# A change to a kernel

A Trainium2 kernel in Tile. Each change is traced through the code before it is run; then its result is given, and at the end why.

## The inputs

From the reference program:

~~~python
D_MODEL = 2048
BATCH = 1
SEQ = 512
DEPTH = 1
MIX_WIDTH = D_MODEL
ATTN_HEADS = 8
HEAD_DIM = 128
ATTN_WIDTH = ATTN_HEADS * HEAD_DIM
LRU_HEADS = 8
LRU_WIDTH = MIX_WIDTH - ATTN_WIDTH
LRU_BLOCK = LRU_WIDTH // LRU_HEADS
CONV_WIDTH = 4
LRU_C = 8.0
D_FF = 4 * D_MODEL
Q_BLOCK = 128
N_MOD = 6
IN_COLS = 3 * ATTN_WIDTH + 2 * LRU_WIDTH
EPS = 1e-6
kernel_name = "hymba_stickbreak_rglru_sqrelu_adaln"
_drawn_inputs = setup_inputs
def setup_inputs(seed: int = 0) -> dict:
    key = jax.random.key(seed)
    ks = jax.random.split(key, 24)
    f32 = jnp.float32
    nrm = lambda k, shape, s: jax.random.normal(k, shape, f32) * s
    u = jax.random.uniform(ks[11], (DEPTH, LRU_WIDTH), f32, 0.9, 0.999)
    a_base = u ** (1.0 / LRU_C)
    lru_lambda = jnp.log(a_base) - jnp.log1p(-a_base)
    return {
        "x": nrm(ks[0], (BATCH, SEQ, D_MODEL), 1.0),
        "c": nrm(ks[1], (BATCH, D_MODEL), 1.0),
        "w_ada": nrm(ks[2], (DEPTH, D_MODEL, N_MOD * D_MODEL), 0.5 * D_MODEL ** -0.5),
        "b_ada": nrm(ks[3], (DEPTH, N_MOD * D_MODEL), 0.02),
        "g_norm_mix": 1.0 + nrm(ks[4], (DEPTH, D_MODEL), 0.02),
        "w_in": nrm(ks[5], (DEPTH, D_MODEL, IN_COLS), D_MODEL ** -0.5),
        "w_conv": nrm(ks[6], (DEPTH, CONV_WIDTH, LRU_WIDTH), CONV_WIDTH ** -0.5),
        "b_conv": nrm(ks[7], (DEPTH, LRU_WIDTH), 0.02),
        "w_rg_a": nrm(ks[8], (DEPTH, LRU_HEADS, LRU_BLOCK, LRU_BLOCK), LRU_BLOCK ** -0.5),
        "b_rg_a": nrm(ks[9], (DEPTH, LRU_WIDTH), 0.02),
        "w_rg_x": nrm(ks[10], (DEPTH, LRU_HEADS, LRU_BLOCK, LRU_BLOCK), LRU_BLOCK ** -0.5),
        "b_rg_x": nrm(ks[12], (DEPTH, LRU_WIDTH), 0.02),
        "lru_lambda": lru_lambda,
        "g_attn_out": 1.0 + nrm(ks[13], (DEPTH, ATTN_WIDTH), 0.02),
        "g_lru_out": 1.0 + nrm(ks[14], (DEPTH, LRU_WIDTH), 0.02),
        "w_out": nrm(ks[15], (DEPTH, MIX_WIDTH, D_MODEL), MIX_WIDTH ** -0.5),
        "g_norm_mlp": 1.0 + nrm(ks[16], (DEPTH, D_MODEL), 0.02),
        "w_mlp_in": nrm(ks[17], (DEPTH, D_MODEL, D_FF), D_MODEL ** -0.5),
        "w_mlp_out": nrm(ks[18], (DEPTH, D_FF, D_MODEL), D_FF ** -0.5),
        "g_norm_final": 1.0 + nrm(ks[19], (D_MODEL,), 0.02),
    }
def setup_inputs(seed=0):
    import zlib
    import numpy as np
    out = dict(_drawn_inputs(seed))
    spreads = {}
    factors = {'g_norm_mix': 8.0,
     'b_conv': 4.353,
     'b_rg_a': 37.388,
     'b_rg_x': 30.725,
     'g_attn_out': 105.027,
     'g_lru_out': 111.875,
     'g_norm_mlp': 17.925,
     'g_norm_final': 24.5}
    for name, (base, spread) in spreads.items():
        noise = np.random.default_rng([zlib.crc32(name.encode()), seed]).standard_normal(out[name].shape)
        drawn = base * np.exp(spread * noise) if base else spread * noise
        out[name] = __import__('jax').numpy.asarray(drawn.astype(out[name].dtype))
    for name, factor in factors.items():
        out[name] = (out[name] * factor).astype(out[name].dtype)
    return out
~~~

## The kernel

This version passes the check below. Parts that the changes do not touch are left out, as marked.

~~~python
import itertools
import math
from contextlib import ExitStack
import concourse.bass as bass
import concourse.tile as tile
from concourse import bass_isa
from concourse import mybir
from concourse._compat import with_exitstack
F32 = mybir.dt.float32
F32R = mybir.dt.float32r
AF = mybir.ActivationFunctionType
ALU = mybir.AluOpType
PSUM = bass.MemoryType.PSUM
P = 128
S = 512
D = 2048
NK = D // P
HEADS = 8
AW = 1024
DFF = 8192
EPS = 1e-6
QSCALE = 128.0 ** -0.5
C_BADA = 0
C_GMIX = 96
C_GMLP = 112
C_GFIN = 128
C_GATT = 144
C_GLRU = 152
C_CONV = 160
C_BCONV = 192
C_BRA = 200
C_BRX = 208
C_LAM = 216
NPK = 224
SH1, SC1, GT1, SH2, SC2, GT2 = range(6)
URGENT = 150
EVAC = 88
PAD, SHIFT = 8, 16
BUFS = {"cb": 2, "a": 64, "ga": 2, "n": 5}
COLS = {
# ... lines 41 to 43 left out
STAGES = {
# ... lines 45 to 49 left out
BANKS = ["mm"] * 4 + ["z"] * 3 + ["o"]
BANKS2 = ["o"] + ["z"] * 3 + ["mm"] * 4
PBUFS = {"mm": 4, "z": 3, "o": 1}
# ... lines 53 to 66 left out
):
    nc = tc.nc
    sp = ctx.enter_context(tc.tile_pool(name="sp", bufs=1))
    region = {}
    pools, split_tag = {}, itertools.cycle(["w4"] * 4 + ["w5"])
    def stage(name):
        side, tags = STAGES[name]
        for tag in [t for t, (_, _, s) in pools.items() if s == side]:
            del pools[tag]
        region[side].close()
        pool = region[side].enter_context(tc.tile_pool(name=name, bufs=1, reuse_waits="tile", side=side))
        for tag, bufs in tags.items():
            pools[tag] = pool, bufs, side
            new(tag)
    pp = ctx.enter_context(tc.tile_pool(name="pp", bufs=1, space=PSUM))
    dp = ctx.enter_context(tc.tile_pool(name="dp", bufs=1, space=bass.MemoryType.DRAM))
    count = [0]
    def T(tag, dt=F32, cols=None):
        return new(next(split_tag) if tag == "w4" else tag, dt, cols)
    def new(tag, dt=F32, cols=None):
        count[0] += 1
        pool, bufs = (sp, BUFS[tag]) if tag in BUFS else pools[tag][:2]
        return pool.tile([P, cols or COLS[tag]], dt, tag=tag, name=f"{tag}_{count[0]}", bufs=bufs)
    def bank(tag):
        count[0] += 1
        return pp.tile([P, S], F32, tag=tag, name=f"ps_{tag}_{count[0]}", bufs=PBUFS[tag])
    def const(cols, name, dt=F32):
        return sp.tile([P, cols], dt, tag=name, name=name)
    act = nc.scalar.activation
    stt = nc.vector.scalar_tensor_tensor
    tt = nc.vector.tensor_tensor
    mm = nc.tensor.matmul
    def f32(ap):
        return ap.bitcast(F32)
    def low(out, full, high):
        tt(out=out, in0=full, in1=f32(high), op=ALU.subtract)
    def split(full, tag):
        h = T(tag, F32R)
        act(h, full, AF.Copy)
        lo = T(tag, F32R)
        low(lo, full, h)
        return h, lo
    vec = const(NPK, "vec")
    ones, ntri, nones_r = const(P, "ones"), const(P, "ntri", F32R), const(P, "nones_r", F32R)
    top = ctx.enter_context(tc.tile_pool(name="top", bufs=1, side="right"))
    cmask, eps, gm2 = const(P, "cmask"), const(1, "eps"), const(NK, "gm2")
    nspl, spe, shb = const(HEADS, "nspl"), const(HEADS, "spe"), const(2 * HEADS, "shb")
    mods, gm1, spl = (top.tile([P, n], F32, tag=t, name=t) for n, t in ((96, "mods"), (NK, "gm1"), (HEADS, "spl")))
# ... lines 115 to 123 left out
    def col(base, j):
        return vec[:, base + j : base + j + 1]
# ... lines 126 to 149 left out
    def later(ins):
        return tc.keep_in_program_order(ins)
    def mod(m, j):
        return mods[:, m * NK + j : m * NK + j + 1]
    class Rows:
        def __init__(self, *ms):
            self.todo = [(m * NK + j, q) for m in ms for j in range(NK) for q in range(2)]
            self.tiles = {}
        def load(self, n, tags):
            queue = nc.sync if tags is MID else nc.sync if tags is LATE else nc.sync
            for _ in range(n):
                if self.todo and tags:
                    i, q = self.todo.pop(0)
                    t = T(next(tags))[:, :1024]
                    later(queue.dma_start(t, w_adaT[i * P : (i + 1) * P, q * 1024 : (q + 1) * 1024]))
                    self.tiles[i, q] = t
# ... lines 166 to 186 left out
    MID = itertools.cycle(["x"])
    LATE = itertools.cycle(["x", "tt"])
    tags2 = [MID]
    def weights(src, tag=None, urgent=URGENT, pin=False):
        n = src.shape[-1] if len(src.shape) == 2 else src.shape[1] * src.shape[2]
        with tc.high_priority(offset=urgent):
# ... lines 193 to 205 left out
    class Half:
        def __init__(self, ap, tok):
            self.ap, self.tok = ap, tok
        def __getitem__(self, at):
            assert at[1] == self.tok
            return self.ap
    def mm3(out, wh, wl, ah, al, start, stop, pin=False, **kw):
        first = mm(out, wh, ah, start=start, stop=False, **kw)
        if pin:
            later(first)
        mm(out, wh, al, start=False, stop=False, **kw)
        mm(out, wl, ah, start=False, stop=stop, **kw)
    def blk(o):
        return slice(o * P, (o + 1) * P)
    class Lane:
        def __init__(self):
            self.queue, self.wait = [], 0.0
        def add(self, *gens):
            self.queue += gens
        def next(self):
            if not self.queue:
                return False
            try:
                self.wait += next(self.queue[0]) or 0.0
            except StopIteration:
                self.queue.pop(0)
            return True
        def run(self, dt):
            self.wait -= dt
            while self.wait <= 1e-6 and self.next():
                pass
            if not self.queue:
                self.wait = max(self.wait, 0.0)
        def drain(self):
            while self.next():
                pass
            self.wait = 0.0
    bg, bgl, bg2 = Lane(), Lane(), Lane()
    def tick(dt=1.0):
        for lane in (bg, bgl, bg2):
            lane.run(dt)
    def ending(load, step, ks, done, dt=0.5):
        w = [load(k) for k in ks]
        for o in range(4):
            for k, w_ in zip(ks, w):
                step(k, w_, [o])
            done(o)
            tick(dt)
    def group(banks, ks, src, operand, done, begun=(0, None)):
        def step(k, w, os=range(4)):
            for o in os:
                mm3(banks[o], w[0][:, blk(o)], w[1][:, blk(o)], *operand(k), k == ks[0], k == ks[-1])
        for i, k in enumerate(ks[:-2]):
            if i == begun[0] and begun[1]:
                begun[1]()
            step(k, weights(src(k)))
            tick()
        ending(lambda k: weights(src(k)), step, ks[-2:], done)
    def rnorm(*args):
        return list(rnorm_steps(*args))[1]
    def rnorm_steps(accs, n, ptag, tok=slice(0, S), r=None):
        m = T("n")[:, tok]
        if ptag is None:
# ... lines 269 to 284 left out
        tt(out=m, in0=m, in1=r, op=ALU.mult)
        stt(out=m, in0=m, scalar=-0.5, in1=r, op0=ALU.mult, op1=ALU.mult)
        stt(out=r, in0=m, scalar=1.5, in1=r, op0=ALU.add, op1=ALU.mult)
        yield r_
    def add_square(acc, src, tmp, first):
        if first:
            act(acc, src, AF.Square)
        else:
            act(tmp, src, AF.Square)
            tt(out=acc, in0=acc, in1=tmp, op=ALU.add)
    XR, XG = 3 * AW, 4 * AW
    acc = T("n")
    xs, xhl, hT = {}, {}, {}
    def load_x(k):
        xs[k] = T("a")
        with tc.high_priority(offset=XPRI):
            ins = nc.sync.dma_start(xs[k], xT[blk(k), :])
            if k == 0:
                later(ins)
        add_square(acc, xs[k], T("n"), k == 0)
    def prep1(k, tags):
        rows.row(SC1, k, tags)
        g = gm1[:, k : k + 1]
        stt(out=g, in0=mod(SC1, k), scalar=1.0, in1=col(C_GMIX, k), op0=ALU.add, op1=ALU.mult)
        h, lo = T("a", F32R), T("a", F32R)
        act(h, xs[k], AF.Copy, scale=g)
        stt(out=lo, in0=xs[k], scalar=g, in1=f32(h), op0=ALU.mult, op1=ALU.subtract)
        xhl[k] = h, lo
    def prep2(k):
        rows.row(SH1, k, EARLY)
        t = xs[k]
        stt(out=t, in0=t, scalar=gm1[:, k : k + 1], in1=r1, op0=ALU.mult, op1=ALU.mult)
        h, lo = T("a", F32R), T("a", F32R)
        act(h, t, AF.Identity, bias=mod(SH1, k))
        stt(out=lo, in0=t, scalar=mod(SH1, k), in1=f32(h), op0=ALU.add, op1=ALU.subtract)
        hT[k] = (h, lo)
    def copy(i, out, src):
        if i % 2:
            act(out, src, AF.Copy)
        else:
            nc.vector.tensor_copy(out, src)
    AHEAD, XPRI = 3, 42
    def weights1(k, halves=(0, 1)):
        return [weights(w_in[blk(k), XR + i * 512 : XR + (i + 1) * 512], tag="a", urgent=min(k * 28, URGENT), pin=True) for i in halves]
    RPRI = 250
    EARLY = itertools.cycle(["x", "tt"] * 3 + ["x"])
# ... lines 331 to 370 left out
    def src_v(k, h0, n):
        return w_in[blk(k), 2 * AW + h0 * P : 2 * AW + (h0 + n) * P]
    def qk_evac(bs, h0, os=range(4)):
        for b in os:
            h, lo = T("a", F32R), T("a", F32R)
            s = QSCALE if b < 2 else 1.0
            with tc.high_priority(offset=EVAC):
                act(h, bs[b], AF.Copy, scale=s)
                stt(out=lo, in0=bs[b], scalar=s, in1=f32(h), op0=ALU.mult, op1=ALU.subtract)
            qk[(b // 2, h0 + b % 2)] = (h, lo)
    def v_mm(bs, w, k, os=range(4)):
        (ah, al), (wh, wl) = hT[k], w
        for b in os:
            mm(bs[b], ah[:, blk(b)], wh, start=k == 0, stop=False)
            mm(bs[b], al[:, blk(b)], wh, start=False, stop=False)
            mm(bs[b], ah[:, blk(b)], wl, start=False, stop=k == NK - 1)
    v_tiles = {}
    def v_evac(bs, h0, os=range(4)):
# ... lines 389 to 411 left out
    def qk_group(h0, begun=(0, None)):
        bs = [bank("mm") for _ in range(4)]
        group(bs, range(NK), lambda k: src_qk[blk(k), :, h0 * P : (h0 + 2) * P], lambda k: hT[k], lambda o: qk_evac(bs, h0, [o]), begun)
    def v_group(h0):
        bs = [bank("mm") for _ in range(4)]
        load, step = lambda k: weights(src_v(k, h0, 4)), lambda k, w, os: v_mm(bs, w, k, os)
        for k in range(NK - 2):
            step(k, load(k), range(4))
            tick()
        ending(load, step, range(NK - 2, NK), lambda o: v_evac(bs, h0, [o]))
# ... lines 422 to 431 left out
        tt(out=spl, in0=spl, in1=e, op=ALU.add)
# ... lines 433 to 453 left out
        tt(out=t, in0=t, in1=r1, op=ALU.mult)
# ... lines 455 to 478 left out
        tt(out=y, in0=pi, in1=y, op=ALU.mult)
        yield 0.5
    def scans(os):
# ... lines 482 to 492 left out
        for i, o in enumerate(os):
            act(m[i], m[i], AF.Sqrt)
        for i, o in enumerate(os):
            y = conv_y[o]
            tt(out=y, in0=m[i], in1=y, op=ALU.mult)
# ... lines 498 to 500 left out
    def lru_out(o0):
        for o in range(o0, o0 + 4):
            act(xg_t[o], xg_t[o], AF.Gelu_apprx_tanh)
        yield 1.0
        for o in range(o0, o0 + 4):
            g = xg_t[o]
            tt(out=g, in0=conv_y[o], in1=g, op=ALU.mult)
            add_square(acc_l, g, T("n"), o == 0)
            yield 1.0
    acc_a = T("n")
    AT = {0: (0, 0), 1: (1, 0), 3: (1, 384), 2: (2, 0)}
    TB = [(0, 512), (512, 512), (1024, 256)]
    def cols(j, t0):
        b, off = AT[j]
        return slice(off + t0 - P * j, off + S - P * j)
    def tcols(j, t0):
        b, off = AT[j]
        return slice(TB[b][0] + off + t0 - P * j, TB[b][0] + off + S - P * j)
    def scores(hd):
        (qh, ql), (kh, kl) = qk[(0, hd)], qk[(1, hd)]
        zb = [bank("z") for _ in range(3)]
        for j in (0, 1, 3, 2):
            out = zb[AT[j][0]][:, cols(j, P * j)]
            mm3(
                out, kh[:, blk(j)], kl[:, blk(j)], qh[:, P * j :], ql[:, P * j :], j != 3, False, pin=j == 0,
                skip_group_check=True,
            )
        e = T("tt")
        for b, v in ((0, slice(0, P)), (1, slice(0, P)), (1, slice(384, S)), (2, slice(0, P))):
            tt(out=zb[b][:, v], in0=zb[b][:, v], in1=cmask, op=ALU.add)
        for b, (o, n) in enumerate(TB):
            act(e[:, o : o + n], zb[b][:, :n], AF.Abs)
        act(e, e, AF.Exp, scale=-1.0)
        act(e, e, AF.Ln, bias=1.0)
        for b, (o, n) in enumerate(TB):
            stt(out=e[:, o : o + n], in0=zb[b][:, :n], scalar=0.0, in1=e[:, o : o + n], op0=ALU.max, op1=ALU.add)
        nh, nl = T("tt", F32R), T("tt", F32R)
        with tc.high_priority(offset=EVAC):
            act(nh, e, AF.Copy)
            low(nl, e, nh)
        return zb, nh, nl
    def shares(zb, nh, nl):
        pin = True
        for part in (nh, nl):
            for j, i in ((j, i) for j in (0, 1, 3, 2) for i in range(j, 4)):
                st = ntri if i == j else nones_r
                ins = mm(
                    zb[AT[j][0]][:, cols(j, P * i)], st, part[:, tcols(i, P * i)], start=False,
                    stop=i == 3 and part is nl, skip_group_check=True,
                )
                if pin:
                    later(ins)
                pin = False
        w = T("tt")
        for b, (o, n) in enumerate(TB):
            act(w[:, o : o + n], zb[b][:, :n], AF.Exp)
        wh, wl = T("tt", F32R), T("tt", F32R)
        act(wh, w, AF.Copy)
        low(wl, w, wh)
        return w, wh, wl
    def values(hd, w, wh, wl):
        ob = bank("o")
        for j in range(4):
            vh, vl = vt[(hd, j)]
            c = tcols(j, P * j)
            mm3(ob[:, P * j :], vh, vl, wh[:, c], wl[:, c], j == 0, j == 3, pin=j == 0)
        o = T("a")
        act(o, ob, AF.Copy)
        add_square(acc_a, o, w[:, :S], hd == 0)
        o_t.append(o)
# ... lines 571 to 585 left out
    def adas(m):
        for j in range(NK):
            if tags2[0] is MID:
                rows2.row(m, j, MID)
                yield pace[0]
            else:
                for q in range(2):
                    rows2.row(m, j, LATE, q)
                    yield pace[0] / 2
        ready.add(m)
    pace = [3.2]
    def ensure(m):
        while m not in ready:
            assert bg2.next()
    mixed = {}
    def mix(k, src, gcol, r):
        stt(out=src, in0=src, scalar=gcol, in1=r, op0=ALU.mult, op1=ALU.mult)
        mixed[k] = split(src, "a")
    def attn_mix():
        r_a = rnorm([acc_a], AW, None)
        yield 2.0
        for o in range(HEADS):
            mix(o, o_t[o], col(C_GATT, o), r_a)
            yield 1.6
    def lru_mix():
        r_l = rnorm([acc_l], AW, None)
        yield 0.93
        for o in range(HEADS):
            mix(HEADS + o, xg_t[o], col(C_GLRU, o), r_l)
            yield 0.42
    def xg_group(o0, tags):
        bs = [bank(t) for t in tags]
        def evac(b):
            t = T("a")
            copy(b, t, bs[b])
            xg_t[o0 + b] = t
        group(bs, range(NK), lambda k: w_in[blk(k), XG + o0 * P : XG + (o0 + 4) * P], lambda k: hT[k], evac)
    bgl.add(lru_shift(), *[conv(o) for o in range(4)])
    bg.add(pair(0))
    qk_group(2)
    bg.drain()
    bg.add(pair(2))
    bg2.add(adas(GT1), adas(SC2), adas(SH2))
    v_group(4)
    bg.drain()
    pace[0] = 1.6
    def recurrence():
        pace[0] = 3.2
        bgl.add(*[gates(o) for o in range(4)], scans(range(4)), *[conv(o) for o in range(4, 8)])
    qk_group(4, (8, recurrence))
    bg.add(pair(4))
    qk_group(6, (8, lambda: bgl.add(*[gates(o) for o in range(4, 8)], scans(range(4, 8)))))
    bg.drain()
    bg.add(pair(6))
    xg_group(0, BANKS[:4])
    bg.drain()
    bgl.drain()
    bg.add(attn_mix())
    bgl.add(lru_out(0))
    tags2[0] = LATE
    rows2.load(5, LATE)
    xg_group(4, BANKS[4:])
    bg.drain()
    bgl.add(lru_out(4))
    bgl.add(lru_mix())
    x1 = {}
    acc1 = T("n")
    ALL = slice(0, S)
    def product(bs, src, operand, ks, tok, first=None, last=None, held=None, keep=None, each=None, part=None, urgent=URGENT):
        first = ks[0] if first is None else first
        last = ks[-1] if last is None else last
        w = {}
        def chunk(bs, k, os=range(4)):
            (wh, wl), (ah, al) = w[k], operand(k)
            for o in os:
                mm3(
                    bs[o][:, tok], wh[:, blk(o)], wl[:, blk(o)], ah[:, tok], al[:, tok], k == first, k == last,
                    skip_group_check=True,
                )
        for k in ks:
            if held is not None and k in held:
                wh, wl = held[k]
            else:
                wh, wl = weights(src(k), keep and keep.get(k), urgent)
                if keep and k in keep:
                    held[k] = (wh, wl)
            w[k] = wh, wl
            if each is None:
                chunk(bs, k)
                tick()
        if each is not None:
            for o in range(len(bs)):
                for i, k in enumerate(ks):
                    part(o, i)
                    chunk(bs, k, [o])
                    tick(0.25)
                each(o)
    def out_src(g):
        return lambda k: w_out[blk(k), g * 512 : (g + 1) * 512]
    def out_evac(outs, g, tok, held=None):
        for o in range(4):
            k = g * 4 + o
            if k not in x1:
                x1[k] = T("a")
            if held:
                xr_ = held[o // 2][:, o % 2 * S : (o % 2 + 1) * S]
            else:
                xr_ = T("n")
                nc.sync.dma_start(xr_[:, tok], xT[blk(k), tok])
            t = x1[k][:, tok]
            stt(out=t, in0=outs[o], scalar=mod(GT1, k), in1=xr_[:, tok], op0=ALU.mult, op1=ALU.add)
            add_square(acc1[:, tok], t, xr_[:, tok], k == 0)
    A_, L_ = list(range(HEADS)), list(range(HEADS, NK))
    mx = lambda k: mixed[k]
    b0, b1 = [bank(t) for t in BANKS[:4]], [bank(t) for t in BANKS[4:]]
    pace[0] = 2.2
    product(b0, out_src(0), mx, A_, ALL, 0, NK - 1)
    product(b1, out_src(1), mx, A_, ALL, 0, NK - 1)
    bgl.drain()
    pace[0] = 2.2
    product(b0, out_src(0), mx, L_, ALL, 0, NK - 1)
    ensure(GT1)
    out_evac(b0, 0, ALL)
    product(b1, out_src(1), mx, L_, ALL, 0, NK - 1)
    out_evac(b1, 1, ALL)
    b0 = [bank(t) for t in BANKS[:4]]
    product(b0, out_src(2), mx, A_, ALL, last=NK - 1)
    ensure(SC2)
    ensure(SH2)
    stage("sums")
    product(b0, out_src(2), mx, L_, ALL, first=0)
    out_evac(b0, 2, ALL)
    stage("mlp")
    stt(
        out=gm2, in0=mods[:, SC2 * NK : (SC2 + 1) * NK], scalar=1.0, in1=vec[:, C_GMLP : C_GMLP + NK],
        op0=ALU.add, op1=ALU.mult,
    )
    KP = NK // 2
    NG = DFF // 512
    HT = 256
    A, B = slice(0, HT), slice(HT, S)
    q_ = lambda i: slice(i * HT, (i + 1) * HT)
    raw_h, raw_l, fin, fin2, half2, other, sums_ = {}, {}, {}, {}, {}, {}, {}
    partD = [dp.tile([P, 6 * S], F32, name=f"part_{g}") for g in range(NG)]
    sumD = [dp.tile([P, 4 * S], F32, name=f"sum_{g}") for g in range(NG)]
    LAST = NG - 4, NG - 3
    p21D = [dp.tile([P, 2 * S], F32, name=f"p21_{g}") if g in LAST else None for g in range(NG)]
    x1D = [dp.tile([P, S], F32, name=f"x1_{k}") for k in range(NK)]
    x2D = [dp.tile([P, S], F32, name=f"x2_{k}") for k in range(4)]
    def prep_a(r2):
        for k in PAIRED:
            j, c = k % KP, k // KP
            if c == 0:
                fin[j], raw_h[j], raw_l[j] = T("a"), T("a", F32R), T("a", F32R)
            t = T("n")[:, :HT]
            stt(out=t, in0=x1[k][:, A], scalar=gm2[:, k : k + 1], in1=r2[:, A], op0=ALU.mult, op1=ALU.mult)
            h = raw_h[j][:, q_(c)]
            act(h, t, AF.Identity, bias=mod(SH2, k))
            act(fin[j][:, q_(c)], t, AF.Identity, bias=mod(SH2, k))
            stt(out=raw_l[j][:, q_(c)], in0=t, scalar=mod(SH2, k), in1=f32(h), op0=ALU.add, op1=ALU.subtract)
            yield 0.7
    def prep_b(r2):
        for k in BACK:
            j, c = k % KP, k // KP
            if c == 0:
                fin2[j] = T("a")
            t = T("n")[:, :HT]
            stt(out=t, in0=x1[k][:, B], scalar=gm2[:, k : k + 1], in1=r2[:, B], op0=ALU.mult, op1=ALU.mult)
            hl = T("a", F32R)
            act(hl[:, q_(0)], t, AF.Identity, bias=mod(SH2, k))
            act(fin2[j][:, q_(c)], t, AF.Identity, bias=mod(SH2, k))
            stt(out=hl[:, q_(1)], in0=t, scalar=mod(SH2, k), in1=f32(hl[:, q_(0)]), op0=ALU.add, op1=ALU.subtract)
            (half2 if c else other)[j] = hl
            yield 0.8
    def sums():
        for j in range(KP)[::-1]:
            f1, f2 = fin[j], fin2[j]
            s12, s34 = T("n"), T("n")
            tt(out=s12[:, q_(0)], in0=f2[:, q_(0)], in1=f2[:, q_(1)], op=ALU.subtract)
            tt(out=s34[:, q_(0)], in0=f1[:, q_(0)], in1=f2[:, q_(0)], op=ALU.subtract)
            tt(out=s12[:, q_(1)], in0=s12[:, q_(0)], in1=f1[:, q_(0)], op=ALU.subtract)
            tt(out=s34[:, q_(1)], in0=f1[:, q_(1)], in1=s12[:, q_(1)], op=ALU.add)
            sums_[j] = [split(t, "a") for t in (s12, s34)]
            yield 3.0 if j > 4 else 1.0
    def norm3(tok, prep, ptag):
        yield 5.0
        rnorm([acc1], D, ptag, tok, r2)
        yield 0.5
        yield from prep(r2)
    def in_src(f0):
        return lambda k: w_mlp_in[blk(k), f0 : f0 + 512]
    def keep_parts(g, r11, r12, r22, r21, dt=1.0):
        for n, r in enumerate((r11, r12, r22, r21)):
            if g:
                act(r, r, AF.Relu)
            act(r, r, AF.Square)
            if n < 3 or p21D[g]:
                for i, t in enumerate(split(r, "a")):
                    dst = (
                        partD[g].rearrange("p (b f i t) -> p b f i t", b=2, f=3, i=2)[:, :, n, i, :] if n < 3
                        else p21D[g].rearrange("p (b i t) -> p b i t", b=2, i=2)[:, :, i, :]
                    )
                    nc.gpsimd.dma_start(dst, f32(t).rearrange("p (b t) -> p b t", b=2))
            yield dt
        dst = sumD[g].rearrange("p (b n t) -> p b n t", b=2, n=4)
        s1, s2 = T("a"), T("a")
        for n, (out, i0, i1, op) in enumerate((
            (s1, r21, r22, ALU.subtract), (s2, s1, r11, ALU.subtract), (r11, r11, r21, ALU.subtract),
            (r12, r12, s2, ALU.add),
        )):
            tt(out=out, in0=i0, in1=i1, op=op)
            nc.gpsimd.dma_start(dst[:, :, n, :], out.rearrange("p (b t) -> p b t", b=2))
            yield dt
    def hold_parts(g, r11, r12, r22, r21):
        out = {}
        for n, r in (("11", r11), ("12", r12), ("22", r22), ("21", r21)):
            act(r, r, AF.Relu)
            act(r, r, AF.Square)
# ... lines 804 to 807 left out
        for n, o, i0, i1, op in (
            ("s1", s1, r21, r22, ALU.subtract), ("s2", s2, s1, r11, ALU.subtract), ("s3", r11, r11, r21, ALU.subtract),
            ("s4", r12, r12, s2, ALU.add),
        ):
            tt(out=o, in0=i0, in1=i1, op=op)
# ... lines 813 to 815 left out
            elif n == "s4":
                for n, o in (("s2", s2), ("s3", r11), ("s4", r12)):
                    out[n] = split(o, "a")
                    yield 0.8
        for b in range(2):
            pairs[2 * g + b] = {n: tuple(t[:, q_(b)] for t in ts) for n, ts in out.items()}
    def relu_half(bs):
        rs = T("a"), T("a")
        for r, b in zip(rs, bs):
            act(r, b, AF.Relu)
        return rs
    PAIRED = [k for j in range(KP) for k in (j, j + KP)]
    BACK = [k for j in range(KP)[::-1] for k in (j, j + KP)]
    def halves(bs):
        return [b[:, q_(i)] for b in bs for i in range(2)]
    def half_product(bs, src, operand, ks, held, keep={}):
        for k in ks:
            wh, wl = held[k] if k in held else weights(src(k), keep.get(k, "w4"))
            if k in keep:
                held[k] = wh, wl
            ah, al = operand(k)
            for o, out in enumerate(halves(bs)):
                mm3(
                    out, wh[:, blk(o)], wl[:, blk(o)], ah, al, k == ks[0] and o % 2 == 0, k == ks[-1],
                    skip_group_check=True,
                )
            tick()
    def mixed_half(tok):
        return lambda k: [t[:, tok] for t in mixed[k]]
    def h2_half(tok):
        def of(k):
            j, c = k % KP, k // KP
            if tok.start == 0:
                return raw_h[j][:, q_(c)], raw_l[j][:, q_(c)]
            side = half2 if c else other
            while j not in side:
                assert bg.next()
            return side[j][:, q_(0)], side[j][:, q_(1)]
        return of
    r2 = T("n")
    order = A_ + L_
    x3 = [T("ts") for _ in range(2)]
    for i, t in enumerate(x3):
        nc.sync.dma_start(
            t.rearrange("p (b t) -> p b t", b=2),
            xT[(12 + 2 * i) * P : (14 + 2 * i) * P, :].rearrange("(b p) t -> p b t", p=P),
        )
    b2 = [bank("z") for _ in range(2)]
    held = {}
    half_product(b2, out_src(3), mixed_half(A), order, held, dict(zip(order[8:], ["w3"] * 3 + ["w4"] * 5)))
    out_evac(halves(b2), 3, A, x3)
    b2 = [bank("mm") for _ in range(2)]
    for k in range(12):
        nc.gpsimd.dma_start(x1D[k], x1[k])
    bg.add(norm3(A, prep_a, "o"))
    half_product(b2, out_src(3), mixed_half(B), order[::-1], held)
    bg.drain()
    with tc.high_priority(offset=URGENT):
        out_evac(halves(b2), 3, B, x3)
    for k in range(12, NK):
        nc.gpsimd.dma_start(x1D[k], x1[k])
    b2 = [bank("z"), bank("mm")]
    bg.add(norm3(B, prep_b, "z"), sums())
    held = {}
    half_product(b2, in_src(0), h2_half(A), PAIRED, held, dict(zip(PAIRED[6:], ["w3"] * 3 + ["ts"] * 2 + ["w4"] * 5)))
    r11, r12 = relu_half(b2)
    b2 = [bank("o"), bank("mm")]
    half_product(b2, in_src(0), h2_half(B), BACK, held)
    r21, r22 = relu_half(b2)
    bg.add(keep_parts(0, r11, r12, r22, r21, 0.7))
    SETW, SETE = 200, 330
    def operands(src):
        with tc.high_priority(offset=SETW):
            r = T("raw")
            nc.sync.dma_start(r.rearrange("p (c f) -> p c f", c=2), src)
            t = T("ts")
            tt(
                out=t[:, : 2 * HT].rearrange("p (a b) -> p a b", a=2),
                in0=r[:, HT : 3 * HT].rearrange("p (a b) -> p a b", a=2),
                in1=r[:, q_(0)].unsqueeze(1).broadcast_to([P, 2, HT]), op=ALU.add,
            )
            h, lo = T("w3", F32R), T("w3", F32R)
            act(h, r[:, HT:], AF.Copy)
            tt(out=t[:, q_(2)], in0=t[:, q_(0)], in1=r[:, q_(2)], op=ALU.add)
            tt(out=t[:, q_(3)], in0=t[:, q_(2)], in1=r[:, q_(3)], op=ALU.add)
            low(lo, r[:, HT:], h)
            out = {n: (h[:, q_(i)], lo[:, q_(i)]) for i, n in enumerate(("11", "22", "21"))}
            h, lo = T("w4", F32R), T("w4", F32R)
            act(h, t, AF.Copy)
            low(lo, t, h)
            for i, n in enumerate(("t1", "t3", "t2", "t4")):
                out[n] = h[:, q_(i)], lo[:, q_(i)]
        return out
    PRODUCTS = [("11", "11"), ("s2", "t2"), ("12", "21"), ("s3", "t3"), ("s1", "t1"), ("s4", "22"), ("22", "t4")]
    turn = itertools.cycle(["z"] * 3 + ["mm"] * 4 + ["o"])
    loaded = [None]
    def strassen(src, acts, after=None, pre=None, before=None, js=range(8), at=0):
        bs = [bank(next(turn)) for _ in PRODUCTS]
        if pre:
            n, ts = pre
            with tc.high_priority(offset=SETE):
                for b, t in zip(bs, ts):
                    act(b, t, AF.Copy)
                for b, t in zip(bs[5:], load_pre(n, (5, 6), nc.scalar)):
                    act(b, t, AF.Copy)
        for n_, j in enumerate(js):
            if before and n_ == at:
                loaded[0] = before()
            w, a = operands(src(j)), acts(j)
            for b, (an, wn) in zip(bs, PRODUCTS):
                (ah, al), (wh, wl) = a[an], w[wn]
                for i in range(2):
                    out, st = b[:, q_(i)], j == js[0] and i == 0 and not pre
                    kw = dict(skip_group_check=True)
                    mm(out, wh[:, blk(i)], ah, start=st, stop=False, **kw)
                    mm(out, wh[:, blk(i)], al, start=False, stop=False, **kw)
                    mm(out, wl[:, blk(i)], ah, start=False, stop=j == js[-1], **kw)
            if after:
                after(j)
            tick()
        return bs
    def combine(bs, c, u, u2, u3):
        p1, p6, p2, p7, p5, p3, p4 = bs
        act(c, p1, AF.Copy)
        tt(out=u2, in0=p6, in1=c, op=ALU.add)
        tt(out=c, in0=p2, in1=c, op=ALU.add)
        tt(out=u3, in0=p7, in1=u2, op=ALU.add)
        tt(out=u, in0=p5, in1=u3, op=ALU.subtract)
        tt(out=u2, in0=p5, in1=u2, op=ALU.subtract)
        tt(out=u2, in0=p3, in1=u2, op=ALU.add)
        tt(out=u3, in0=p4, in1=u3, op=ALU.add)
        return c, u2, u, u3
    def acts_in(j):
        while j not in sums_:
            assert bg.next()
        rh, rl, (s12, s34) = raw_h[j], raw_l[j], sums_[j]
        return {
            "11": (rh[:, q_(0)], rl[:, q_(0)]), "12": (rh[:, q_(1)], rl[:, q_(1)]),
            "22": (half2[j][:, q_(0)], half2[j][:, q_(1)]),
            "s1": (s12[0][:, q_(0)], s12[1][:, q_(0)]), "s2": (s12[0][:, q_(1)], s12[1][:, q_(1)]),
            "s3": (s34[0][:, q_(0)], s34[1][:, q_(0)]), "s4": (s34[0][:, q_(1)], s34[1][:, q_(1)]),
        }
    pairs, loaded_s = {}, {}
    def load_pair(p):
        g, b = p // 2, p % 2
        ts = [T("a", F32R) for _ in range(3)]
        for f, t in enumerate(ts):
            nc.sync.dma_start(f32(t), partD[g][:, (b * 3 + f) * S : (b * 3 + f + 1) * S])
        ss = [T("a", F32R) for _ in range(2)]
        for i, t in enumerate(ss):
            nc.sync.dma_start(f32(t), sumD[g][:, (b * 2 + i) * S : (b * 2 + i + 1) * S])
        loaded_s[p] = ss
        pairs[p] = {n: (t[:, q_(0)], t[:, q_(1)]) for n, t in zip(("11", "12", "22"), ts)}
    def split_pair(p):
        for i, t in enumerate(loaded_s.pop(p)):
            h = T("a", F32R)
            act(h, f32(t), AF.Copy)
            low(t, f32(t), h)
            for n in range(2):
                pairs[p][f"s{2 * i + n + 1}"] = h[:, q_(n)], t[:, q_(n)]
    def acts_out(q):
        p = ORDER[q]
        while p not in pairs:
            assert bg.next()
        return pairs[p]
    NO, NP = 4, DFF // 256
    parts = [
        (0, range(8)), (1, range(8)), (2, range(8)), (3, range(16)), (2, range(8, 16)), (1, range(8, 16)), (0, range(8, 24)),
        (1, range(16, 24)), (2, range(16, 24)), (3, range(16, 28)), (0, range(24, NP)), (1, range(24, NP)), (2, range(24, NP)),
    ]
    final = range(28, NP)
    ORDER = [28, 29, 0, 1, 2, 3, 30, 31] + list(range(4, 28))
    sets = [p for _, ps in parts for p in ps]
    todo = {}
    for q, p in enumerate(ORDER):
        if p < NP - 4:
            use = sets.index(q)
            todo.setdefault(use - 7 - q % 8 + q % 8 * 3 // 2, []).append((load_pair, p))
            todo.setdefault(use - 2, []).append((split_pair, p))
    at = itertools.count(-8)
    def after_set():
        for f, p in todo.get(next(at), []):
            f(p)
    LEAD, ROWS = 3, (2.7, 1.3)
    def ada_late(m):
        def load(i):
            t = T("n")
            tc.keep_in_program_order(nc.sync.dma_start(t, w_adaT[(m * NK + i // 4) * P : (m * NK + i // 4 + 1) * P, i % 4 * S : (i % 4 + 1) * S]))
            return t
        ts = [load(i) for i in range(LEAD)]
        for i in range(4 * NK):
            t, q = ts.pop(0), i % 4
            if i + LEAD < 4 * NK:
                ts.append(load(i + LEAD))
            yield pace[0]
            if q == 0:
                ga = T("ga")
            ins = stt(
                out=t, in0=t, scalar=1.0, in1=cb[q // 2][:, q % 2 * S : (q % 2 + 1) * S], op0=ALU.mult, op1=ALU.mult,
                accum_out=ga[:, q : q + 1],
            )
            tc.keep_in_program_order(ins)
            if q == 3:
                tt(out=ga[:, :2], in0=ga[:, :2], in1=ga[:, 2:4], op=ALU.add)
                stt(
                    out=mod(m, i // 4), in0=ga[:, 0:1], scalar=ga[:, 1:2], in1=col(C_BADA, m * NK + i // 4),
                    op0=ALU.add, op1=ALU.add,
                )
        ready.add(m)
    pace[0] = ROWS[0]
    w_pair = w_mlp_in.rearrange("(c k p) f -> k p c f", c=2, p=P)
    for g in range(1, NG):
        if g == 2:
            bg2.add(ada_late(GT2))
        last = (lambda j: after_set()) if g == NG - 1 else None
        bs = strassen(lambda j: w_pair[j][:, :, g * 512 : (g + 1) * 512], acts_in, last, js=range(KP)[:: -1 if g == 1 else 1])
        with tc.high_priority(offset=SETE):
            r = [T("a") for _ in range(4)]
            q11, q12, q22, q21 = combine(bs, *r)
            rs = q12, q11, q21, q22
        bg.add((keep_parts if g < NG - 2 else hold_parts)(g, *rs))
    pace[0] = ROWS[1]
    bg2.wait += 5.0
    prodD = [[dp.tile([P, S], F32, name=f"prod_{n}_{i}") for i in range(7)] for n in range(NO)]
    w_blocks = w_mlp_out.rearrange("(g c b p) d -> g b p c d", c=2, b=2, p=P)
    x2 = {}
    acc2 = None
    def load_pre(n, js, queue=nc.gpsimd):
        ts = [T("n") for _ in js]
        for t, j in zip(ts, js):
            queue.dma_start(t, prodD[n][j])
        return ts
    def quarters(n, q11, q12, q22, q21):
        for i in range(2):
            for q, o, tok in ((q11, 2, A), (q12, 0, A), (q22, 0, B), (q21, 2, B)):
                yield n * 4 + o + i, tok, q[:, q_(i)]
    yD = [dp.tile([P, S], F32, name=f"y_{i}") for i in range(4)]
    p21 = {}
    nxt = None
    def load_x2(ks, src):
        for k in ks:
            x2[k] = T("a")
            nc.gpsimd.dma_start(x2[k], src[k])
    for i, (n, ps) in enumerate(parts):
        seen = {m for m, _ in parts[: i + 1]}
        left = [m for m, _ in parts[i + 1 :]]
        def before():
            if left and left[0] in seen:
                ensure(GT2)
                return left[0], load_pre(left[0], range(5))
        def after(p, n=n, early=(ps[4],) if n not in left and n < NO - 1 else ()):
            after_set()
            if p in early:
                load_x2(range(n * 4, n * 4 + 4), x1D)
            if i == len(parts) - 1 and p == ps[5]:
                load_x2(range(12, NK), x1D)
        src = lambda q: w_blocks[ORDER[q] // 2][ORDER[q] % 2][:, :, n * 512 : (n + 1) * 512]
        bs = strassen(src, acts_out, after, nxt, before, ps, 12 if i == 3 else 0)
        nxt = loaded[0]
        if n not in left:
            cs = [T("cb"), T("cb")]
            qs = [t[:, j * S : (j + 1) * S] for t in cs for j in range(2)]
            with tc.high_priority(offset=SETE):
                qs = combine(bs, *qs)
            if n == NO - 1:
                for q, d in zip(qs, yD):
                    nc.gpsimd.dma_start(d, q)
                continue
            if acc2 is None:
                acc2 = T("a")
            with tc.high_priority(offset=SETW):
                for k, tok, q in quarters(n, *qs):
                    t = x2[k][:, tok]
                    stt(out=t, in0=q, scalar=mod(GT2, k), in1=t, op0=ALU.mult, op1=ALU.add)
                for k, q in zip(range(n * 4, n * 4 + 4), qs):
                    add_square(acc2, x2[k], q, k == 0)
                    if n == 0:
                        nc.gpsimd.dma_start(x2D[k], x2[k])
        else:
            with tc.high_priority(offset=SETE):
                for j, b in enumerate(bs):
                    t = T("a")
                    copy(j + 1, t, b)
                    nc.gpsimd.dma_start(prodD[n][j], t)
    rf = T("n")
    NF = DFF // P
    final = ORDER[final[0] :]
    last = [p // 2 * 4 + c * 2 + p % 2 for p in final for c in range(2)]
    b4 = [bank(next(turn)) for _ in range(4)]
    ys = [T("n") for _ in range(4)]
    for t, d in zip(ys, yD):
        nc.sync.dma_start(t, d)
    for k, tok, q in quarters(NO - 1, *ys):
        act(b4[k % 4][:, tok], q, AF.Copy)
    for p in final:
        t = T("a", F32R)
        nc.sync.dma_start(f32(t), p21D[p // 2][:, p % 2 * S : (p % 2 + 1) * S])
        p21[p] = t[:, q_(0)], t[:, q_(1)]
    load_x2(range(4), x2D)
    def hid_half(tok):
        def of(f):
            p, c = f // 4 * 2 + f % 2, f // 2 % 2
            h, lo = pairs[p][("11", "12")[c]] if tok.start == 0 else pairs[p]["22"] if c else p21[p]
            return Half(h, tok), Half(lo, tok)
        return of
    def outp_src(g):
        return lambda k: w_mlp_out[blk(k), g * 512 : (g + 1) * 512]
    def mlp_evac(bs, k0, tok, os=None):
        for o in range(len(bs)) if os is None else os:
            k = k0 + o
            t = x2[k][:, tok]
            stt(out=t, in0=bs[o][:, tok], scalar=mod(GT2, k), in1=t, op0=ALU.mult, op1=ALU.add)
    rp = {}
    def square(tok, k):
        q = T("ts" if k < 14 else "cb")
        act(q[:, tok], x2[k][:, tok], AF.Square)
        sq[k] = q
    def sums(tok, k):
        if k == 11:
            rp[tok.start] = bank("z")
        mm(rp[tok.start][:, tok], ones, sq[k][:, tok], start=k == 11, stop=k == NK - 1)
    sq = {11: acc2}
    def norm4(tok):
        rnorm(None, D, rp[tok.start], tok, rf)
        yield 1.0
        for k in range(NK):
            t = x2[k][:, tok]
            stt(out=t, in0=t, scalar=col(C_GFIN, k), in1=rf[:, tok], op0=ALU.mult, op1=ALU.mult)
            (nc.scalar if k % 2 else nc.sync).dma_start(outT[blk(k), tok], t)
            yield 0.7
    held = {}
    tags = ["w4"] * 3 + ["w3"] * 2 + ["w4"] * 2 + ["w3"]
    product(b4, outp_src(3), hid_half(A), last, A, -1, -1, held=held, keep=dict(zip(last, tags)))
    mlp_evac(b4, 12, A)
    for k in range(12, NK):
        square(A, k)
    def part(o, i):
        if o == 0 and i == 3:
            for k in range(11, NK):
                sums(A, k)
            bg.add(norm4(A))
        if o > 0 and i == 3:
            sums(B, 10 + o)
    def each(o):
        mlp_evac(b4, 12, B, [o])
        square(B, 12 + o)
    product(b4, outp_src(3), hid_half(B), last, B, -1, last[-1], held=held, each=each, part=part)
    bg.drain()
    sums(B, 14)
    sums(B, 15)
    bg.add(norm4(B))
    bg.drain()
TABLES = [
    ("natural_log_exp_and_others", {AF.Ln, AF.Exp}),
# ... lines 1170 to 1175 left out
def place_tables(nc):
    block = max(nc.main_func.blocks, key=lambda b: len(b.instructions))
    special = set().union(*(fs for _, fs in TABLES))
    todo = list(block.instructions)
    uses = [(n, i.func) for n, i in enumerate(todo) if i.opcode == "Activation" and i.func in special]
    at, done, before = 0, {}, -1
    while at < len(uses):
        run = lambda fs: next((m for m in range(at, len(uses)) if uses[m][1] not in fs), len(uses))
        name, fs = max(TABLES, key=lambda t: run(t[1]))
        done.setdefault(before, []).append(name)
        at = run(fs)
        before = uses[at - 1][0]
    first = next(n for n, i in enumerate(todo) if i.opcode == "Activation")
    out = []
    for n, i in enumerate(todo):
        if n == first:
            out += [("load", x) for x in done.get(-1, [])]
        out.append(i)
# ... lines 1194 to 1200 left out
    for b in nc.main_func.blocks:
        if b is not block and any(i.name in names for i in b.instructions):
            b.instructions = [i for i in b.instructions if i.name not in names]
    block.instructions = made
def _layout(inputs):
    import numpy as np
    f = lambda n: np.asarray(inputs[n])
    cols = lambda a: a.reshape(-1, P).T
    pk = np.concatenate(
        [
# ... lines 1211 to 1221 left out
def kernel(**inputs):
# ... lines 1223 to 1226 left out
    from concourse.bass_utils import run_bass_kernel_spmd as _run
    nc = _bacc.Bacc("TRN2", target_bir_lowering=False, num_devices=1)
    arrays, args = {}, []
    for name, a in _layout(inputs).items():
        a = _np.ascontiguousarray(a)
        arrays[f"in_{name}_dram"] = a
        args.append(nc.dram_tensor(f"in_{name}_dram", a.shape, _mybir.dt.from_np(a.dtype), kind="ExternalInput").ap())
    args.append(nc.dram_tensor("out_0_dram", (D, S), F32, kind="ExternalOutput").ap())
    with _tile.TileContext(nc) as tc:
        hybrid_layer_kernel(tc, *args)
    place_tables(nc)
# ... lines 1238 to 1240 left out
~~~

## The check

Each version is built for the chip and then run in the instruction-level simulator with its race detector on. The run must end, and the outputs must be finite and agree with the reference within bounds. A version can fail by a data race, a semaphore race, a deadlock, NaN or inf, wrong values, a read of memory that it has not written, or a refusal by the build. The simulator fills memory that was never written with NaN and refuses most reads of bytes that still belong to an earlier tile. Tile gives a tile its slot at its first write; tiles of one tag take their slots in the order in which the code first writes them, while other ready work may be reordered; a deadlock over slots is found when the kernel is built.

## Change 1, to the kernel above

~~~diff
--- before.py
+++ after.py
@@ -722,6 +722,7 @@
     )
     KP = NK // 2
     NG = DFF // 512
+    PLAIN = range(KP)[::-1][:2]
     HT = 256
     A, B = slice(0, HT), slice(HT, S)
     q_ = lambda i: slice(i * HT, (i + 1) * HT)
@@ -757,8 +758,8 @@
             stt(out=hl[:, q_(1)], in0=t, scalar=mod(SH2, k), in1=f32(hl[:, q_(0)]), op0=ALU.add, op1=ALU.subtract)
             (half2 if c else other)[j] = hl
             yield 0.8
-    def sums():
-        for j in range(KP)[::-1]:
+    def sums(js):
+        for j in js:
             f1, f2 = fin[j], fin2[j]
             s12, s34 = T("n"), T("n")
             tt(out=s12[:, q_(0)], in0=f2[:, q_(0)], in1=f2[:, q_(1)], op=ALU.subtract)
@@ -766,7 +767,7 @@
             tt(out=s12[:, q_(1)], in0=s12[:, q_(0)], in1=f1[:, q_(0)], op=ALU.subtract)
             tt(out=s34[:, q_(1)], in0=f1[:, q_(1)], in1=s12[:, q_(1)], op=ALU.add)
             sums_[j] = [split(t, "a") for t in (s12, s34)]
-            yield 3.0 if j > 4 else 1.0
+            yield 3.0
     def norm3(tok, prep, ptag):
         yield 5.0
         rnorm([acc1], D, ptag, tok, r2)
@@ -875,14 +876,14 @@
     for k in range(12, NK):
         nc.gpsimd.dma_start(x1D[k], x1[k])
     b2 = [bank("z"), bank("mm")]
-    bg.add(norm3(B, prep_b, "z"), sums())
+    bg.add(norm3(B, prep_b, "z"), sums(range(KP)[::-1][len(PLAIN):]))
     held = {}
     half_product(b2, in_src(0), h2_half(A), PAIRED, held, dict(zip(PAIRED[6:], ["w3"] * 3 + ["ts"] * 2 + ["w4"] * 5)))
     r11, r12 = relu_half(b2)
     b2 = [bank("o"), bank("mm")]
     half_product(b2, in_src(0), h2_half(B), BACK, held)
     r21, r22 = relu_half(b2)
-    bg.add(keep_parts(0, r11, r12, r22, r21, 0.7))
+    bg.add(keep_parts(0, r11, r12, r22, r21, 0.7), sums(PLAIN[::-1]))
     SETW, SETE = 200, 330
     def operands(src):
         with tc.high_priority(offset=SETW):
@@ -907,9 +908,28 @@
                 out[n] = h[:, q_(i)], lo[:, q_(i)]
         return out
     PRODUCTS = [("11", "11"), ("s2", "t2"), ("12", "21"), ("s3", "t3"), ("s1", "t1"), ("s4", "22"), ("22", "t4")]
+    QUADS = [(2, "11", 1, "12", 3), (5, "11", 0, "12", 2), (7, "21", 0, "22", 2), (6, "21", 1, "22", 3)]
     turn = itertools.cycle(["z"] * 3 + ["mm"] * 4 + ["o"])
+    def plain(src, a, bs, first):
+        with tc.high_priority(offset=SETW):
+            r = T("raw")
+            nc.sync.dma_start(r.rearrange("p (c f) -> p c f", c=2), src)
+            h, lo = T("w4", F32R), T("w4", F32R)
+            act(h, r, AF.Copy)
+            low(lo, r, h)
+        for n, *terms in QUADS:
+            for an, q in zip(terms[::2], terms[1::2]):
+                ah, al = a[an]
+                for i in range(2):
+                    out, w = bs[n][:, q_(i)], slice(q * HT + i * P, q * HT + (i + 1) * P)
+                    st = first and i == 0 and an in ("11", "21")
+                    kw = dict(stop=False, skip_group_check=True)
+                    mm(out, h[:, w], ah, start=st, **kw)
+                    mm(out, h[:, w], al, start=False, **kw)
+                    mm(out, lo[:, w], ah, start=False, **kw)
+        tick()
     loaded = [None]
-    def strassen(src, acts, after=None, pre=None, before=None, js=range(8), at=0):
+    def strassen(src, acts, after=None, pre=None, before=None, js=range(8), at=0, side=None):
         bs = [bank(next(turn)) for _ in PRODUCTS]
         if pre:
             n, ts = pre
@@ -918,6 +938,13 @@
                     act(b, t, AF.Copy)
                 for b, t in zip(bs[5:], load_pre(n, (5, 6), nc.scalar)):
                     act(b, t, AF.Copy)
+        if side is not None:
+            x = bank(next(turn))
+            for j in PLAIN:
+                plain(src(j), acts_plain(j), bs + [x], j == js[0])
+            with tc.high_priority(offset=SETE):
+                act(side, x, AF.Copy)
+            js = js[len(PLAIN):]
         for n_, j in enumerate(js):
             if before and n_ == at:
                 loaded[0] = before()
@@ -925,7 +952,7 @@
             for b, (an, wn) in zip(bs, PRODUCTS):
                 (ah, al), (wh, wl) = a[an], w[wn]
                 for i in range(2):
-                    out, st = b[:, q_(i)], j == js[0] and i == 0 and not pre
+                    out, st = b[:, q_(i)], j == js[0] and i == 0 and not pre and (side is None or bs.index(b) in (0, 1, 3, 4))
                     kw = dict(skip_group_check=True)
                     mm(out, wh[:, blk(i)], ah, start=st, stop=False, **kw)
                     mm(out, wh[:, blk(i)], al, start=False, stop=False, **kw)
@@ -934,13 +961,17 @@
                 after(j)
             tick()
         return bs
-    def combine(bs, c, u, u2, u3):
+    def combine(bs, c, u, u2, u3, side=False):
         p1, p6, p2, p7, p5, p3, p4 = bs
         act(c, p1, AF.Copy)
         tt(out=u2, in0=p6, in1=c, op=ALU.add)
         tt(out=c, in0=p2, in1=c, op=ALU.add)
         tt(out=u3, in0=p7, in1=u2, op=ALU.add)
-        tt(out=u, in0=p5, in1=u3, op=ALU.subtract)
+        if side:
+            tt(out=u, in0=u, in1=u3, op=ALU.subtract)
+            tt(out=u, in0=p5, in1=u, op=ALU.add)
+        else:
+            tt(out=u, in0=p5, in1=u3, op=ALU.subtract)
         tt(out=u2, in0=p5, in1=u2, op=ALU.subtract)
         tt(out=u2, in0=p3, in1=u2, op=ALU.add)
         tt(out=u3, in0=p4, in1=u3, op=ALU.add)
@@ -955,6 +986,11 @@
             "s1": (s12[0][:, q_(0)], s12[1][:, q_(0)]), "s2": (s12[0][:, q_(1)], s12[1][:, q_(1)]),
             "s3": (s34[0][:, q_(0)], s34[1][:, q_(0)]), "s4": (s34[0][:, q_(1)], s34[1][:, q_(1)]),
         }
+    def acts_plain(j):
+        rh, rl = raw_h[j], raw_l[j]
+        out = {n: (rh[:, q_(i)], rl[:, q_(i)]) for i, n in enumerate(("11", "12"))}
+        out.update({n: (t[j][:, q_(0)], t[j][:, q_(1)]) for n, t in (("21", other), ("22", half2))})
+        return out
     pairs, loaded_s = {}, {}
     def load_pair(p):
         g, b = p // 2, p % 2
@@ -1028,10 +1064,11 @@
         if g == 2:
             bg2.add(ada_late(GT2))
         last = (lambda j: after_set()) if g == NG - 1 else None
-        bs = strassen(lambda j: w_pair[j][:, :, g * 512 : (g + 1) * 512], acts_in, last, js=range(KP)[:: -1 if g == 1 else 1])
+        side = T("a") if g == 1 else None
+        bs = strassen(lambda j: w_pair[j][:, :, g * 512 : (g + 1) * 512], acts_in, last, js=range(KP)[:: -1 if g == 1 else 1], side=side)
         with tc.high_priority(offset=SETE):
-            r = [T("a") for _ in range(4)]
-            q11, q12, q22, q21 = combine(bs, *r)
+            r = [side if side is not None and i == 1 else T("a") for i in range(4)]
+            q11, q12, q22, q21 = combine(bs, *r, side=side is not None)
             rs = q12, q11, q21, q22
         bg.add((keep_parts if g < NG - 2 else hold_parts)(g, *rs))
     pace[0] = ROWS[1]
~~~

### Trace

1. Hunks in order.
   - `PLAIN = range(KP)[::-1][:2]` is 7, 6.
   - `sums(js)` takes its list of j, and its yield becomes a flat 3.0.
   - The lane `bg` first gets `sums` of 5..0. After `keep_parts(0)` it gets `sums(PLAIN[::-1])`, that is 6, 7.
   - `QUADS` and `plain` add direct products into `bs[2]`, `bs[5]`, `bs[6]` and an eighth bank, using tags `raw` and `w4`.
   - `strassen` takes `side`, runs `plain` for j = 7, 6, copies the eighth bank to `side`, and restricts the start flags.
   - `combine` adds `side` into `u`.
   - `acts_plain` hands out raw halves.
   - The g loop makes `side = T("a")` at g == 1.

2. Is the algebra right? `r` holds B11, B12, B21, B22 in quarters 0..3. `combine` returns q11 = 11·B12+12·B22, q12 = 11·B11+12·B21, q22 = 21·B11+22·B21 and q21 = 21·B12+22·B22. `QUADS` puts these into p2 (only in `c`), p3 (only in `u2`), `side` and p4 (only in `u3`), each entering with a plus sign. In `u`, side − u3 and then p5 + u gives p5 − u3 + side. The values agree.

3. Are the start flags right? At j=7, `st` is set at i=0 for "11" or "21", the first matmul in each of banks 2, 5, 7 and 6. The Trainium skill's PSUM page says `first_mm` clears the bits of the whole bank, so i=1 overwrites and later terms add. At j=5 only indices 0, 1, 3, 4 start, so the plain sums survive. The eighth bank is read with no `stop`, but `scores` also reads its banks after matmuls with stop False, and the skill gives `last_mm` no observable effect.

4. Are operands legal and written? `plain` uses F32R `h` and `lo` of 1024 columns, the width `operands` gives `w4`. `raw_h`, `raw_l`, `half2` and `other` for 7 and 6 come from `prep_a` and `prep_b`, which have already run for them before the plain products. Each new vector op has at most one PSUM input. `sums` is redefined only later, after its last old call.

5. Do banks still fit at the end? `turn` advances 15·7 + 13·7 + 1 = 197, which is 5 mod 8, so `b4` becomes mm, mm, o, z. The two `rp` banks take the other two z slots. Three z fit `PBUFS`.

6. Do "a" slots still fit? `BUFS` gives 64. From g=2 on, what lives to the end of the g loop is `raw_h` 8, `raw_l` 8, `half2` 8 and `sums_` 8·4 = 32: 56 in all, all read by `acts_in` at every later g. Eight remain. A finished `combine` holds 4 until its `keep_parts` is done, and `keep_parts` itself needs 2 for each `split(r, "a")`, then s1 and s2. So if one set's `keep_parts` has not gone far when the next `combine` writes, 56+4+4 = 64 and nothing is left for a split. Does the lane `bg` keep up?

7. Lane time. With C the sum of yields and t the ticks, a step runs once C ≤ t. Take t=0 at `bg.add(norm3(B, ...), ...)`, where the preceding `bg.drain()` set wait to 0. `norm3` costs 5.0+0.5, and `prep_b` 16·0.8, ending at C=18.3. The two half products give 32 ticks, and item m of `prep_b` is ready before its use, so nothing is forced.
   - Old code: `sums` at 3, 3, 3 and then five at 1 ends at 32.3. `keep_parts(0)` costs 8·0.7 and ends at 37.9, inside g=1's ticks 33..40. The empty queue resets wait to 0, and `keep_parts(1)`, eight steps of 1.0, finishes in g=2's eight ticks. That is consistent with passing at 64.
   - New code: six `sums` at 3.0 run at C = 18.3, 21.3, 24.3, 27.3, 30.3 and 33.3 and end at 36.3 (j=0 at t=34, before its use).

8. New code, g=1: two plain ticks plus six make t=33..40. `keep_parts(0)` starts at t=37, two steps (36.3, 37.0), then 37.7 at t=38, 38.4 at t=39, 39.1 and 39.8 at t=40. Six of its eight steps are done and C=40.5. `combine` for g=1 then writes three more "a" beside `side`. Live here: 24 + 24 (six `sums_`) + 4 (`fin`, `fin2` of 6, 7) + 4 + 4, plus s1 and s2: at most 62. It fits.

9. g=2, t=41..48. Step 7 runs at t=41, and step 8 at t=42, giving C=41.9. Then `sums` j=6 runs at t=42, C=44.9, and j=7 at t=45, C=47.9. Trips 6 and 7 of `acts_in` find both present, so no forced `bg.next()` helps. `keep_parts(1)`, queued behind, gets its first step only at t=48, C=48.9.

10. After tick 48 `combine` for g=2 writes 4 "a". Holders: 56 lasting, the 4 of g=1 and the 4 of g=2, which makes 64. Step 1's split pair goes when its DMAs finish. At t=49 step 2 of `keep_parts(1)` runs `split(r, "a")` for r12 and needs a slot.

11. Can any holder be released without that slot?
   - g=1's r12 and r22 still await their splits.
   - r21 is read by `s1` and by `r11 - r21`, and r11 by `s2`. Both `s1` and `s2` are "a" tiles first written after the split.
   - g=2's four go to `keep_parts(2)`, behind it in the lane.
   - The 56 are read by matmuls up to g=15. Those need banks freed by later `combine` calls, whose "a" tiles come after the split in the tag's order.

   Every release lies behind the blocked first write, so the build meets a cycle over slots. Priority does not help, because one tag's first writes keep code order.

12. Could the count be too high? `other` is gone after the plain products. `fin` and `fin2` are gone after `sums`. `x1` has no reader after `prep_b` and its stores. `raw_h`/`raw_l` are 8 tiles each because they are made only at c == 0. The total stands at 64 + 2. The hidden `weights` body is not called in the g loop, and the left-out lines of `hold_parts` matter only from g=14.

13. Weighing: products, flags, banks and operand legality close. The deferred `sums` of 6, 7 at 3.0 each push `keep_parts(1)` past the `combine` of g=2, so the 64 slots of "a" are full when it needs two more. The forecast is a slot deadlock found at build, on every schedule. The remaining doubt is the hand-run lane timing.

Verdict before the run: it deadlocks (chance of passing: 9 in 100).

### Result

The version deadlocked.

~~~text
DeadlockException: Deadlock detected!
Tile a_1738_8653 (needed by I-8654, InstActivation from kernel.py::105) is waiting for a slot of tag 'a' of pool 'sp' (bufs=64); all of that tag's slots are held by a_1395_6587, a_1396_6588, a_1400_6612, a_1401_6613, a_1407_6654, a_1408_6655, a_1414_6684, a_1415_6685, a_1423_6731, a_1424_6732, a_1430_6761, a_1431_6762, a_1437_6791, a_1438_6792, a_1446_6838, a_1447_6839, a_1473_7006, a_1481_7037, a_1491_7085, a_1500_7132, a_1507_7162, a_1516_7209, a_1523_7239, a_1532_7282, a_1535_7304, a_1536_7306, a_1537_7308, a_1538_7310, a_1541_7354, a_1542_7356, a_1543_7358, a_1544_7360, a_1547_7404, a_1548 [cut]
Tile n_1777_8967 (needed by I-8968, InstDMACopy from kernel.py::1039) is waiting for a slot of tag 'n' of pool 'sp' (bufs=5); all of that tag's slots are held by n_1660_8135, n_1681_8269, n_1706_8454, n_1740_8660, n_1755_8787.
Tile ps_o_1797_9104 (needed by I-9130, InstMatmult from kernel.py::957) is waiting for a slot of tag 'o' of pool 'pp' (bufs=1); all of that tag's slots are held by ps_o_1725_8588.
Tile ps_z_1798_9105 (needed by I-9136, InstMatmult from kernel.py::957) is waiting for a slot of tag 'z' of pool 'pp' (bufs=3); all of that tag's slots are held by ps_z_1726_8589, ps_z_1727_8590, ps_z_1728_8591.
Tile ps_mm_1801_9108 (needed by I-9154, InstMatmult from kernel.py::957) is waiting for a slot of tag 'mm' of pool 'pp' (bufs=4); all of that tag's slots are held by ps_mm_1729_8592, ps_mm_1730_8593, ps_mm_1731_8594, ps_mm_1796_9103.
Tile w3_1829_9306 (needed by I-9308, InstActivation from kernel.py::899) is waiting for a slot of tag 'w3' of pool 'mlp' (bufs=6); all of that tag's slots are held by w3_1805_9114, w3_1806_9115, w3_1814_9181, w3_1815_9182, w3_1822_9245, w3_1823_9246.
Tile w4_1825_9252 (needed by I-9254, InstTensorTensor from kernel.py::102) is waiting for a slot of tag 'w4' of pool 'sums' (bufs=4); all of that tag's slots are held by w4_1807_9120, w4_1808_9121, w4_1816_9187, w4_1824_9251.
[cut]
~~~

## Trying a fix

Steps 9 to 11 found it: `a_1738_8653` is `h` in `split`, kernel.py::105, facing all 64 slots of 'a'; the holder list is cut. The flat `yield 3.0` sets it off. A repair must let `keep_parts(1)` finish before the `combine` of g=2, keeping both `sums` groups.

~~~diff
--- before.py
+++ after.py
@@ -768,5 +768,5 @@
             tt(out=s34[:, q_(1)], in0=f1[:, q_(1)], in1=s12[:, q_(1)], op=ALU.add)
             sums_[j] = [split(t, "a") for t in (s12, s34)]
-            yield 3.0
+            yield 3.0 if 2 < j < 6 else 1.0
     def norm3(tok, prep, ptag):
         yield 5.0
~~~

The first `sums` group ends at 30.3, so `keep_parts(0)` runs from 32 to 37.6 and the sums of 6 and 7 end at 39.6. `keep_parts(1)` then takes all eight steps in ticks 41 to 47, before the next `combine`. Lasting tiles plus g=1's four make 60, leaving room for a split. Earlier sums match the old pace; two `other` tiles live longer. Wrong values or a hidden later fault remain possible. Chance of passing: 84 in 100.

The patched version passed the check.

The pass agrees with the lane arithmetic and shows no second fault within the check; the patched version was not run on a chip. The try asked for more than is needed in saying that `keep_parts(1)` must finish before the `combine` of g=2: its last request for an "a" tile is `s2`, in the sixth of its eight steps, and after that it only releases tiles. The patch cures the slot cycle for the check: `keep_parts(1)` asks for its tiles before the g=2 `combine`. It keeps the direct products, `side` and both groups of `sums`, and gives up only the flat spacing of 3.0. The true number of tiles held at the peak was not printed.

## Why change 1 failed

The check states the deciding rule: tiles of one tag are first written in code order. A consumer in a paced lane must therefore request its tiles before later producers fill the tag's last free slots, where every holder's release lies behind that request.

Before the change, all `sums` and `keep_parts(0)` ended at 37.9. The lane was empty before g=1 ended, its wait was reset, and each `keep_parts` finished before the next `combine`.

On a chip. The build stops while the instructions are being ordered, so no program exists and nothing reaches a chip.

On a chip. The build stops while the instructions are being ordered, so no program exists and nothing reaches a chip.

The trace in hindsight. The forecast of the deadlock was right, and steps 9 to 11 decided it. Recounted, 18.3, 36.3, 41.9, 47.9 and 56+4+4 all hold.

Step 6 is loose: "holds 4 until its `keep_parts` is done" is false for `r22`, whose last reader is the `s1` subtraction in the fifth step, and for `r21`, whose last reader is the `r11 - r21` subtraction in the seventh. At the blocked second step all four are still held, so the 64 stands.

The doubt over hand-run lane timing is settled by tile 1738 falling directly after the first `operands` of g=3. The first result could not test the algebra, start flags or final banks of steps 2 to 5. The patched version leaves those lines alone and passed, so they held in the simulator. The jam on tag `n` was not foreseen.

To carry over. When a change delays or reorders work in a paced lane, rerun the lane's accumulated yields against the ticks, and count the tag's slots at the moment the next producer writes while the delayed consumer still needs new tiles of that same tag.
